# A change to a kernel

A Trainium2 kernel in raw Bass. Each change is traced through the code before it is run; then its result is given, and at the end why.

## The inputs

From the reference program:

~~~python
D_MODEL = 1024
BATCH = 1
SEQ = 512
DEPTH = 1
D_MIX = 2 * D_MODEL
D_POOL = D_MIX // 2
D_MLSTM = D_MIX - D_POOL
POOL_WINDOWS = (2, 4, 8, 16)
N_POOL_GROUPS = len(POOL_WINDOWS)
POOL_GROUP_DIM = D_POOL // N_POOL_GROUPS
N_HEADS = 4
HEAD_DIM = D_MLSTM // N_HEADS
QKV_BLOCK = 4
N_QKV_BLOCKS = D_MLSTM // QKV_BLOCK
CONV_WIDTH = 5
CHUNK = 128
N_DIRS = 2
EPS = 1e-6
NEG_INF = -1e30
DEPTH_2 = 2
N_MIXERS = 2
HEAD_DIM_2 = 64
ROPE_THETA = 10000.0
NORM_EPS = 1e-6
NSA_HEADS = 16
NSA_KV_HEADS = 4
CMP_LEN = 32
CMP_STRIDE = 16
CMP_HIDDEN = 256
SLC_LEN = 64
SLC_TOPK = 16
WIN_LEN = 512
FORCE_BONUS = 1e4
SLC_Q_CHUNK = 16
NSA_IN_DIM = NSA_HEADS * HEAD_DIM_2 + 6 * NSA_KV_HEADS * HEAD_DIM_2 + 3 * NSA_HEADS
SWA_HEADS = 16
SWA_KV_HEADS = 2
SWA_WINDOW = 128
SWA_IN_DIM = SWA_HEADS * HEAD_DIM_2 + 2 * SWA_KV_HEADS * HEAD_DIM_2
Q_BLOCK = 128
D_FF = 2816
CONV_WIDTH_2 = 3
N_A = (DEPTH_2 + 1) // 2
N_B = DEPTH_2 // 2
_drawn_inputs = setup_inputs
def setup_inputs(seed=0):
    out = dict(first_inputs(seed))
    for name, value in second_inputs(seed + 1).items():
        if name != "x":
            out[name + "_2"] = value
    return out
def setup_inputs(seed=0):
    import zlib
    import numpy as np
    out = dict(_drawn_inputs(seed))
    spreads = {}
    factors = {'conv_b': 3.187,
     'nsa_cmp_pe_2': 6.799,
     'nsa_gate_b_2': 3.787,
     'swa_b_qkv_2': 2.982,
     'swa_sinks_2': 59.28,
     'swa_b_o_2': 23.921,
     'ffn_conv_b_2': 3.977,
     'norm_mix_2': 6.056,
     'norm_ffn_2': 2.712,
     'norm_final_2': 7.768}
    for name, (base, spread) in spreads.items():
        noise = np.random.default_rng([zlib.crc32(name.encode()), seed]).standard_normal(out[name].shape)
        drawn = base * np.exp(spread * noise) if base else spread * noise
        out[name] = __import__('jax').numpy.asarray(drawn.astype(out[name].dtype))
    for name, factor in factors.items():
        out[name] = (out[name] * factor).astype(out[name].dtype)
    return out
~~~

## The kernel

This version passes the check below. Parts that the changes do not touch are left out, as marked.

~~~python
from contextlib import ExitStack
import numpy as np
import concourse.bass as bass
from concourse import mybir
F32 = mybir.dt.float32
F32R = mybir.dt.float32r
BF16 = mybir.dt.bfloat16
ALU = mybir.AluOpType
ACT = mybir.ActivationFunctionType
AX = mybir.AxisListType
P = 128
S = 512
NT = S // P
D = 1024
KT = D // P
EPS = 1e-6
HEADS = 4
HD = 256
# ... lines 19 to 23 left out
DH = 64
NG = 4
CMP = 31
CP = 32
# ... lines 28 to 32 left out
SPL = 2
STAGES = [("in", 32), ("wo_pool", 8), ("wo_m", 8), ("nsa", 21), ("nsa_o", 8), ("gu0", 2 * FT),
          ("down0", FT), ("swa", 10), ("swa_o", 8), ("gu1", 2 * FT), ("down1", FT)]
W0, T0, _w, _t = {}, {}, 0, 0
for _name, _n in STAGES:
    W0[_name], T0[_name] = _w, _t
    _w += _n
    _t += 0 if _name.startswith("down") else _n
NW = _w
IN_ORDER = [t for n in range(8) for t in (2 * n, 2 * n + 1, 16 + n)] + list(range(24, 32))
SWA_ORDER = [9, *range(9)]
IN_AT = {t: p for p, t in enumerate(IN_ORDER)}
def stored(w):
# ... lines 46 to 52 stand in the diff
        _ring = [0, 1, 4, 5] if _name == "nsa" and _j < 16 else RING.get(_name, [0, 1])
        BANK.append(_ring[_j % len(_ring)])
        HELD.append(_last.get(BANK[-1], -1))
        _last[BANK[-1]] = len(BANK) - 1
EDGES = ["wo_pool", "wo_m", "nsa_o", "gu0", "swa_o", "gu1"]
LAST_TILE = {"wo_pool": KT - 1, "wo_m": KT - 1, "nsa_o": KT - 1, "gu0": 2 * FT - 1, "swa_o": KT - 1, "gu1": 2 * FT - 1}
GATED = ["nsa", "gu0", "swa", "gu1"]
LEFT = [4, 5, 6, 7, 2, 3, 0, 1]
def x_left(stage, k):
    return (KT - 1) * EDGES.index(stage) + k + 1
def last_in_bank(bank, stage, n):
    return max((T0[stage] + j for j in range(n) if BANK[T0[stage] + j] == bank), default=-1)
XST = [("in", 8), ("wo_pool", 8), ("wo_m", 8), ("nsa", 8), ("gu0", 8), ("down0", FT),
       ("swa", 8), ("gu1", 8), ("down1", FT)]
# ... lines 67 to 70 left out
COLS, _c = {}, 0
for _name, _n in [("g_in", 8), ("g_out", 8), ("pool_scale", 8), ("conv_w", 40), ("conv_b", 8), ("mh", 8),
                  ("skip", 8), ("b_gates", 1), ("g_mix0", 8), ("g_mix1", 8), ("g_ffn0", 8), ("g_ffn1", 8),
                  ("g_fin", 8), ("b_q", 8), ("b_k", 1), ("b_v", 1), ("b_o", 8), ("fcw0", 3 * FT), ("fcw1", 3 * FT),
                  ("fcb0", FT), ("fcb1", FT), ("pe_k", 32), ("pe_v", 32)]:
    COLS[_name] = _c
    _c += _n
# ... lines 78 to 87 stand in the diff
class Steps:
    def __init__(self, eng, sem):
        self.eng, self.sem, self.n, self.off = eng, sem, 0, 0
    def mark(self, ins):
        ins.then_inc(self.sem, 1)
        self.n += 1
        return self.n
    def wait(self, n=None):
        self.eng.wait_ge(self.sem, self.off + (self.n if n is None else n))
def build(nc, a):
    with ExitStack() as ctx:
        def sb(name, shape, dt=F32):
            return ctx.enter_context(nc.sbuf_tensor("sb_" + name, shape, dt))
        def sem(name):
            return ctx.enter_context(nc.semaphore(name))
        R = sb("resid", [P, KT, S])
        XH = sb("x_hi", [P, KT, S], F32R)
        XL = sb("x_lo", [P, KT, S], F32R)
        raw = sb("raw", [P, RAW, KT, P])
        WH = sb("w_hi", [P, SPL, KT, P], F32R)
        WL = sb("w_lo", [P, SPL, KT, P], F32R)
# ... lines 109 to 112 left out
        identb = sb("identb", [P, P], BF16)
        masks = sb("masks", [P, 3, P], BF16)
# ... lines 115 to 117 left out
        PS = ctx.enter_context(nc.psum_tensor("ps", [P, 8, S], F32))
# ... lines 119 to 136 left out
        H = carve(o_u, NT, 1024)
# ... lines 138 to 166 left out
        QN = carve(o + 2048, KT, S)
# ... lines 168 to 218 left out
        tile_split = sem("tile_split")
        tile_used = sem("tile_used")
# ... lines 221 to 255 left out
        s_mm, nmax, p_exp, pt_mm, pt_d, pt_a, w_ready, w_copied, o_mm, o_done, merged = (
            sem(x) for x in ("s_mm", "nmax", "p_exp", "pt_mm", "pt_d", "pt_a", "w_ready", "w_copied",
# ... lines 258 to 264 left out
        def psum(bank, n=S):
            return PS[:, bank, 0:n]
# ... lines 267 to 269 left out
        def _(sp):
# ... lines 271 to 284 left out
            for w in range(RAW, NW):
                if w == RAW:
                    sp.wait_ge(w0_lo, 1)
                else:
                    sp.wait_ge(tile_split, w - RAW)
# ... lines 290 to 295 left out
        def _(pool):
# ... lines 297 to 300 left out
            def attention_out(stage, units, v0, swa):
                pool.wait_ge(tile_used, W0[stage])
# ... lines 303 to 305 left out
                for u in range(groups):
# ... lines 307 to 309 left out
                    pool.wait_ge(o_done, v0 + n * u + 1)
                    if not swa:
                        step.mark(nc.gpsimd.tensor_tensor(t, t, CO[:, c:c + pairs, at], ALU.add))
                        pool.wait_ge(o_done, v0 + 2 * u + 2)
# ... lines 314 to 316 left out
                    for r in range(pairs):
                        step.mark(nc.gpsimd.tensor_copy(XH[:, c + r, at], t[:, r]))
                        step.wait()
                        nc.gpsimd.tensor_tensor(XL[:, c + r, at], t[:, r], XH[:, c + r, at].bitcast(F32), ALU.subtract
                                                ).then_inc(merged, 1)
# ... lines 322 to 326 left out
            for w in range(1, NW):
# ... lines 328 to 331 left out
                for stage in GATED:
                    if w == W0[stage] + 1:
                        pool.wait_ge(xl_ready, X0[stage] + KT)
# ... lines 335 to 339 left out
                nc.gpsimd.tensor_tensor(WL[:, w % SPL], raw[:, w % RAW], WH[:, w % SPL].bitcast(F32), ALU.subtract
                                        ).then_inc(tile_split, 1)
# ... lines 342 to 351 left out
        def _(act):
# ... lines 353 to 359 left out
            def high(w):
# ... lines 361 to 363 left out
                if w >= SPL:
                    act.wait_ge(tile_used, w - SPL + 1)
                nc.scalar.copy(WH[:, w % SPL], raw[:, w % RAW]).then_inc(hi_made, 1)
# ... lines 367 to 374 left out
            def times_gain(ready, gain, behind=None, order=range(KT)):
                for n, k in enumerate(order):
# ... lines 377 to 379 left out
                    nc.scalar.mul(XH[:, k], R[:, k], col(gain, k)).then_inc(xh_ready, 1)
# ... lines 381 to 411 left out
            act.wait_ge(tile_used, W0["wo_pool"])
            for k in range(KT):
                act.wait_ge(yp_ready, k + 1)
                nc.scalar.copy(XH[:, k], SZ[:, k]).then_inc(xh_ready, 1)
            for j in range(KT):
                act.wait_ge(xl_ready, X0["wo_pool"] + j + 1)
# ... lines 418 to 462 left out
            for h in range(HEADS - 1):
# ... lines 464 to 467 left out
                if h == HEADS - 2:
# ... lines 469 to 471 left out
                    for n in range(12):
                        hh = H[:, n % NT, HD * (n // NT):HD * (n // NT + 1)]
                        nc.scalar.activation(hh, hh, ACT.Identity, scale=rv[:, n:n + 1], bias=mb[:, n:n + 1]).then_inc(xhat, 1)
# ... lines 475 to 482 left out
            def gated_high(k):
                if k < KT - 1:
                    act.wait_ge(x_free, x_left("wo_pool", k))
                else:
                    act.wait_ge(tile_used, W0["wo_m"])
                act.wait_ge(*((ym_ready, k + 1) if k < 6 else (yg_ready, k - 5)))
                nc.scalar.copy(XH[:, k], MZ[:, k]).then_inc(xh_ready, 1)
# ... lines 490 to 499 left out
            def two_squares(k):
                act.wait_ge(freed, T0["wo_m"] + k + 1)
# ... lines 502 to 509 left out
            times_gain(lambda k: (freed, T0["wo_m"] + k + 1), "g_mix0", "wo_m")
# ... lines 511 to 520 left out
            def compressed_tokens(tokens):
                for n in tokens:
                    for hh in range(2):
                        half, to = slice(DH * hh, DH * hh + DH), slice(DH * (n % 2), DH * (n % 2) + DH)
                        tok = VC[half].rearrange("p j (c x) -> p j x c", x=CLEN // 2)
                        out = XB[1][to, n // 2].rearrange("p (j h) c -> p h j c", h=2)
                        nc.scalar.activation(out[:, hh, :, 0:CMP], tok[:, :, n % 16, n // 16:n // 16 + CMP], ACT.Identity,
                                             bias=cols[half, COLS["pe_v"] + n:COLS["pe_v"] + n + 1]).then_inc(xv_ready, 1)
            def hidden(kv, n):
                act.wait_ge(hid_mm, n)
                nc.scalar.activation(HID[kv], PS[:, 2 + kv, 0:2 * P].rearrange("p (a b c) -> p a b c", a=2, b=NG),
                                     ACT.Gelu_apprx_tanh).then_inc(hid_ready, 1)
            for j in range(4, 16):
                high(W0["nsa"] + j + 2)
                if j == 4:
                    act.wait_ge(freed, T0["nsa"] + 2)
# ... lines 537 to 571 left out
            high(W0["nsa_o"])
# ... lines 573 to 576 left out
            high(W0["nsa_o"] + 1)
            values_out(2)
            c_tout(2)
            c_out(1)
            values_out(3)
            c_tout(3)
            c_out(2)
            c_out(3)
            def attention(units, v0, swa, last_query=None):
# ... lines 586 to 608 stand in the diff
                def copy_weight(v):
                    c, pairs, m, i = units[v - v0]
                    act.wait_ge(o_mm, v + 1)
                    if v >= 2:
                        act.wait_ge(o_done, v - 1)
                    nc.scalar.copy(WB[:, v % 2, 0:pairs], PS[:, v % 2, 2 * P:2 * P + P * pairs].rearrange("p (r q) -> p r q", q=P)
                                   ).then_inc(w_copied, 1)
                last = v0 + len(units)
                exps(v0)
                for v in range(v0, last):
                    if v + 1 < last:
                        exps(v + 1)
                    if last_query and v == v0:
                        last_query(0)
                    evac(v)
                    if v > v0:
                        copy_weight(v - 1)
                    if last_query and v == v0 + 1:
                        last_query(1)
                copy_weight(last - 1)
            def residual_squares(stage, q):
                done = lambda k: (freed, T0[stage] + k + 1)
                for k in range(KT - 1):
                    high(W0[stage] + k + 2)
                    square(q, k, done)
            def ffn(layer, q):
# ... lines 635 to 643 left out
                def hidden_high(f):
                    act.wait_ge(mid_ready, layer * FT + f + 1)
                    nc.scalar.copy(XH[:, f % 4], MID[:, f]).then_inc(xh_ready, 1)
# ... lines 647 to 656 left out
                for f in range(FT):
# ... lines 658 to 663 left out
                    if f + 4 < FT:
                        act.wait_ge(tile_used, wd + f + 1)
                        hidden_high(f + 4)
            attention(NSA_UNITS, 0, False)
            residual_squares("nsa_o", 3)
            times_gain(lambda k: (freed, T0["nsa_o"] + k + 1), "g_ffn0", "nsa_o")
# ... lines 670 to 682 left out
            def add_bias(j):
                if j == 0:
                    act.wait_ge(freed, T0["swa"] + 1)
                    b, bias = TB[:, 0], col("b_v")
                else:
                    act.wait_ge(q_scaled, j)
                    b, bias = psum(BANK[T0["swa"] + j]), col("b_k") if j == 1 else col("b_q", j - 2)
# ... lines 690 to 707 left out
            attention(SWA_UNITS, len(NSA_UNITS), True, last_query)
            residual_squares("swa_o", 5)
            times_gain(lambda k: (freed, T0["swa_o"] + k + 1), "g_ffn1", "swa_o")
# ... lines 711 to 719 left out
            nc.scalar.activation(tok_std, PS[:, 4:8, 0], ACT.Sqrt, scale=1.0 / D, bias=eps).then_inc(std_ready, 1)
# ... lines 721 to 729 left out
        def _(dve):
            step = Steps(dve, dve_step)
            def split_rest(x, gain, order=range(KT), at=0):
                for n, k in enumerate(order):
                    dve.wait_ge(xh_ready, X0[x] + at + n + 1)
                    nc.vector.scalar_tensor_tensor(XL[:, k], R[:, k], col(gain, k), XH[:, k].bitcast(F32),
# ... lines 736 to 750 left out
            def product(stage, j):
                dve.wait_ge(tile_used, W0[stage] + j + 1)
                return BANK[T0[stage] + j]
            def lo(stage, k, src):
                dve.wait_ge(xh_ready, X0[stage] + k + 1)
                nc.vector.tensor_tensor(XL[:, k], src, XH[:, k].bitcast(F32), ALU.subtract).then_inc(xl_ready, 1)
            def add_residual(stage, bias=None, tiles=range(KT), behind=None):
                for k in tiles:
                    b = product(stage, k)
# ... lines 760 to 769 left out
            nc.vector.tensor_copy(WH[:, 0], raw[:, 0]).then_inc(w0_hi, 1)
            dve.wait_ge(w0_hi, 1)
            nc.vector.tensor_tensor(WL[:, 0], raw[:, 0], WH[:, 0].bitcast(F32), ALU.subtract).then_inc(w0_lo, 1)
# ... lines 773 to 781 left out
            step.mark(nc.vector.memset(U[:, :, US - UPAD:US], 0.0))
            step.wait()
            def set_up(j):
                if j == 1:
                    dve.wait_ge(consts_in, 16 * 13)
                if 1 <= j <= 3:
# ... lines 788 to 794 stand in the diff
                                            ).then_inc(bdt_ready, 1)
                if j == 4:
                    for dst, src in ((identb[:], ident[:]), (masks[:], masks32), (cmask[:], cmask32)):
                        step.mark(nc.vector.tensor_copy(dst, src))
                if j == 5:
                    for p in px:
# ... lines 801 to 836 left out
            def gate_weights():
                step.mark(nc.vector.tensor_tensor(wg, wg, wqkv.rearrange("p n k o -> p (n k o)").unsqueeze(2)
                                                  .broadcast_to([P, 96, 16]), ALU.mult))
                step.wait()
                step.mark(nc.vector.tensor_reduce(wgm[:, :, 0:16], wg.rearrange("p (x o) g -> p x g o", o=4), AX.X, ALU.add))
                step.wait()
                nc.vector.tensor_tensor(wgm[:, 0:8, 0:16], wgm[:, 0:8, 0:16], wgm[:, 8:16, 0:16], ALU.add).then_inc(bd_ready, 1)
            for p, t in enumerate(IN_ORDER[:3 * KT]):
                if t < 8:
                    conv_tile(p, t)
                elif t < 16:
# ... lines 848 to 862 left out
            for j in range(KT):
                lo("wo_pool", j, SZ[:, j])
# ... lines 865 to 871 left out
            step.mark(nc.vector.scalar_tensor_tensor(lf[64:128], PS[64:128, 6, :], 0.0, t[64:128], ALU.min, ALU.subtract))
# ... lines 873 to 876 left out
            nc.vector.tensor_tensor(A[0:64], PS[0:64, 6, :], F[0:64], ALU.subtract).then_inc(a_ready, 1)
# ... lines 878 to 884 left out
            add_residual("wo_pool", tiles=range(2))
            offs = [[0, 512, 896, 1152], [0, 128, 384, 768]]
            def nearest(h):
                for d in range(2):
# ... lines 889 to 891 left out
                    nc.vector.tensor_tensor(WD[:, d], psum(6 + d).rearrange("p (j t) -> p j t", j=NT),
                                            masks[:, d].unsqueeze(1).broadcast_to([P, NT, P]), ALU.add).then_inc(wd_ready, 1)
# ... lines 894 to 943 left out
            add_residual("wo_pool", tiles=range(2, 4))
# ... lines 945 to 958 left out
                    add_residual("wo_pool", tiles=[4 + h])
# ... lines 960 to 966 left out
            for n in range(12, 16):
                hh = H[:, n % NT, HD * (n // NT):HD * (n // NT + 1)]
                nc.vector.tensor_scalar(hh, hh, mv[:, n, 0:1], rv[:, n:n + 1], ALU.subtract, ALU.mult).then_inc(xhat_last, 1)
            add_residual("wo_pool", tiles=[KT - 2])
# ... lines 971 to 981 left out
            add_residual("wo_pool", tiles=[KT - 1])
# ... lines 983 to 1014 left out
            def compressed_tokens(groups):
                pe0 = COLS["pe_k"]
                for g in groups:
                    half = slice(DH * (g % 2), DH * (g % 2) + DH)
# ... lines 1019 to 1043 left out
            def compressed_keys():
                dve.wait_ge(cmp_mm, 1)
                for odd in range(2):
                    q = slice(DH * odd, DH * odd + DH)
                    nc.vector.tensor_copy(BDK[q, :, CP * odd:CP * odd + CP],
                                          PS[q, 2, 2 * P:3 * P].rearrange("p (g o c) -> p g o c", g=2, o=2)[:, :, odd]
                                          ).then_inc(cmp_ready, 1)
            def compressed_values():
                dve.wait_ge(cmp_mm, 2)
                for r in range(4):
                    q = slice(32 * r, 32 * r + 32)
                    nc.vector.tensor_copy(BDV[q, :, r, :], PS[q, 4, 0:2 * P].rearrange("p (g d) -> p g d", g=2)[:, :, 0:DH]
                                          ).then_inc(cmp_ready, 1)
            for n in range(8):
                rotary(psum(product("nsa", 8 + n)), csr, snr, QN[:, n], float(DH) ** -0.5, t0 + 9 + n)
# ... lines 1059 to 1063 left out
            def c_arg(i):
                s_ = PS[:, 2:4, :].rearrange("p a (r c) -> p a r c", c=P)[:, :, :, 0:2 * CP]
# ... lines 1066 to 1069 left out
                for gp in range(2):
                    step.mark(nc.vector.tensor_reduce(cst[:, 0, 8 * gp:8 * gp + 8],
                                                      s_[:, gp].rearrange("p r (o c) -> p r o c", c=CP), AX.X, ALU.max, negate=True))
# ... lines 1073 to 1075 left out
                for gp in range(2):
                    ins = nc.vector.tensor_tensor(
                        SX[i % 2][:, 8 * gp:8 * gp + 8].rearrange("p (r o) c -> p r o c", o=2),
                        s_[:, gp].rearrange("p r (o c) -> p r o c", c=CP),
                        cst[:, 0, 8 * gp:8 * gp + 8].rearrange("p (r o) -> p r o", o=2).unsqueeze(3).broadcast_to([P, 4, 2, CP]),
# ... lines 1081 to 1085 left out
            def c_norm(i):
                dve.wait_ge(cs_exp, i + 1)
                step.mark(nc.vector.tensor_reduce(cst[:, 1], SX[i % 2], AX.X, ALU.add))
# ... lines 1089 to 1097 left out
                nc.vector.tensor_tensor(SX[i % 2], SX[i % 2], cst[:, 2].unsqueeze(2).broadcast_to([P, HQ, CP]), ALU.mult
# ... lines 1099 to 1102 left out
            nc.vector.tensor_copy(HIDR, HID[1].rearrange("p a (g o) c -> p (a g) (o c)", g=2).unsqueeze(2)
                                  .broadcast_to([P, NG, 2, 2 * CP])).then_inc(kv_ready, 1)
# ... lines 1105 to 1111 left out
            nc.vector.tensor_tensor(GT, psum(7).rearrange("p (t x) -> p t x", x=P)[:, :, 0:48],
                                    rows[:, 0:48].unsqueeze(1).broadcast_to([P, NT, 48]), ALU.add).then_inc(gt_raw, 1)
# ... lines 1114 to 1123 left out
            c_norm(3)
            def attention(units, v0, swa, queries=None):
                def maxima(v):
                    c, pairs, m, i = units[v - v0]
                    n = P * pairs * len(key_tiles(i, swa))
                    dve.wait_ge(s_mm, v + 1)
                    b = 2 + 2 * (v % 2)
# ... lines 1131 to 1154 stand in the diff
                    if v >= 2:
                        dve.wait_ge(o_mm, v - 1)
                    if swa:
                        step.mark(nc.vector.tensor_tensor(inv, total, esk[:, v % 4, :, 0:pairs], ALU.add))
                        step.wait()
                        step.mark(nc.vector.reciprocal(inv, inv))
                        step.wait()
# ... lines 1162 to 1169 left out
                def output(v):
                    c, pairs, m, i = units[v - v0]
                    dve.wait_ge(o_mm, v + 1)
                    u = (v - v0) // (1 if swa else 2)
                    if u >= 2:
                        dve.wait_ge(merged, chunks[u - 2])
                    dve.wait_ge(w_copied, v + 1)
                    nc.vector.tensor_tensor(TO[u % 2][m][:, 0:pairs], PS[:, v % 2, 0:P * pairs].rearrange("p (r q) -> p r q", q=P),
                                            WB[:, v % 2, 0:pairs], ALU.mult).then_inc(o_done, 1)
                chunks, done = [], NT * KT if swa else 0
                for c, pairs, m, i in units:
# ... lines 1181 to 1183 left out
                last = v0 + len(units)
                maxima(v0)
                if queries:
                    queries(0)
                maxima(v0 + 1)
                if queries:
                    queries(1)
                evac(v0)
                weight(v0)
                if queries:
                    queries(2)
                for v in range(v0, last):
                    if v + 2 < last:
                        maxima(v + 2)
                    if v + 1 < last:
                        evac(v + 1)
                        weight(v + 1)
                    if v > v0:
                        output(v - 1)
                output(last - 1)
            def ffn(layer):
                st, t0 = f"gu{layer}", T0[f"gu{layer}"]
# ... lines 1206 to 1209 left out
                def rest(f):
                    dve.wait_ge(xh_ready, X0[f"down{layer}"] + f + 1)
                    nc.vector.tensor_tensor(XL[:, f % 4], MID[:, f], XH[:, f % 4].bitcast(F32), ALU.subtract).then_inc(xl_ready, 1)
# ... lines 1213 to 1239 left out
                for n, k in enumerate(LEFT):
                    if n < KT - 1:
                        dve.wait_ge(down_mm, (KT - 1) * layer + n + 1)
                    else:
                        dve.wait_ge(tile_used, W0[f"down{layer}"] + FT)
# ... lines 1245 to 1249 left out
            add_residual("nsa_o", tiles=range(KT - 1), behind=lambda k: k and add_square(3, k))
            split_rest("gu0", "g_ffn0", range(5))
            add_residual("nsa_o", tiles=[KT - 1])
# ... lines 1253 to 1263 left out
            t0 = T0["swa"]
# ... lines 1265 to 1270 left out
            def turned(j):
                dve.wait_ge(qb_ready, j + 1)
                rotary(psum(BANK[t0 + j]), cs, sn, KS[:, 0] if j == 1 else QN[:, j - 2],
# ... lines 1274 to 1286 left out
            attention(SWA_UNITS, len(NSA_UNITS), True, queries)
            add_residual("swa_o", "b_o", tiles=range(KT - 1), behind=lambda k: k and add_square(5, k))
            split_rest("gu1", "g_ffn1", range(5))
            add_residual("swa_o", "b_o", tiles=[KT - 1])
            split_rest("gu1", "g_ffn1", range(5, KT), 5)
# ... lines 1292 to 1306 left out
        def _(pe):
# ... lines 1308 to 1317 left out
            def wait_bank(t):
                if HELD[t] >= 0:
                    pe.wait_ge(freed, HELD[t] + 1)
            def channel_major(stage, j, n):
                w, t = W0[stage] + j, T0[stage] + j
                wait_bank(t)
                pe.wait_ge(*((hi_made, w) if j == 1 and stage in GATED else (tile_split, w)))
                s = w % SPL
                order = LEFT if stage == "swa" else range(KT)
                if j == 0 and stage != "in" and stage not in MERGED:
                    for n_, k in enumerate(order):
                        pe.wait_ge(xh_ready, X0[stage] + n_ + 1)
                        mm(psum(BANK[t]), WH[:, s, k], XH[:, k], start=(n_ == 0), stop=False)
                        mm(psum(BANK[t]), WL[:, s, k], XH[:, k], start=False, stop=False)
                    for n_, k in enumerate(order):
                        pe.wait_ge(xl_ready, X0[stage] + n_ + 1)
                        ins = mm(psum(BANK[t]), WH[:, s, k], XL[:, k], start=False, stop=(n_ == KT - 1))
                    ins.then_inc(tile_used, 1)
                    return
                if j == 1 and stage in GATED:
                    for x in (XH, XL):
                        for k in range(KT):
                            mm(psum(BANK[t]), WH[:, s, k], x[:, k], start=(x is XH and k == 0), stop=False)
                    pe.wait_ge(tile_split, w)
                    for k in range(KT):
                        ins = mm(psum(BANK[t]), WL[:, s, k], XH[:, k], start=False, stop=(k == KT - 1))
# ... lines 1344 to 1352 stand in the diff
                    mm(out, WH[:, s, k], XH[:, k], start=(k == 0), stop=False)
                    mm(out, WH[:, s, k], XL[:, k], start=False, stop=False)
                    ins = mm(out, WL[:, s, k], XH[:, k], start=False, stop=(k == KT - 1))
                    if LAST_TILE.get(stage) == j and k < KT - 1:
                        ins.then_inc(x_free, 1)
                ins.then_inc(tile_used, 1)
            def first_tile():
                pe.wait_ge(w0_hi, 1)
                for k in range(KT):
                    pe.wait_ge(xh_ready, k + 1)
                    mm(psum(BANK[0]), WH[:, 0, k], XH[:, k], start=(k == 0), stop=False)
                    if k == 0:
                        pe.wait_ge(w0_lo, 1)
                    mm(psum(BANK[0]), WL[:, 0, k], XH[:, k], start=False, stop=False)
                    if k >= 1:
                        pe.wait_ge(xl_ready, k)
                        mm(psum(BANK[0]), WH[:, 0, k - 1], XL[:, k - 1], start=False, stop=False)
                pe.wait_ge(xl_ready, KT)
                ins = mm(psum(BANK[0]), WH[:, 0, KT - 1], XL[:, KT - 1], start=False, stop=True)
                ins.then_inc(tile_used, 1)
            def second_tile():
                pe.wait_ge(hi_made, 1)
                for k in range(KT):
                    mm(psum(BANK[1]), WH[:, 1, k], XH[:, k], start=(k == 0), stop=False)
                for k in range(KT):
                    mm(psum(BANK[1]), WH[:, 1, k], XL[:, k], start=False, stop=False)
                pe.wait_ge(tile_split, 1)
# ... lines 1380 to 1387 stand in the diff
                        channel_major(stage, j, n)
                    if j == (2 if stage in ("in", "swa") else 1) and q is not None:
                        two_norms() if q == 2 else norm(q)
                    if stage == "swa" and j == 0:
                        pe.wait_ge(down_added, KT)
                    if stage == "swa" and j == 4:
                        turn_values(10, TB[:, 0], qb_ready, 1, 5)
                    if stage == "nsa" and j in (13, 14):
                        hidden_product(j - 13)
                    if stage == "in" and j in (10, 12):
                        merge_maps(j // 12)
            def hidden_product(kv):
                pe.wait_ge(*((xv_ready, 64) if kv else (xb_ready, 16)))
                pe.wait_ge(consts_in, 16 * 18)
                for ht in range(2):
                    for m in range(16):
                        ins = mm(PS[:, 2 + kv, P * ht:P * (ht + 1)], CW1[kv][:, m, P * ht:P * (ht + 1)],
                                 XB[kv][:, m].rearrange("p g c -> p (g c)"), start=(m == 0), stop=(m == 15))
                ins.then_inc(hid_mm, 1)
            def compressed_values():
                pe.wait_ge(kv_ready, 1)
                pe.wait_ge(freed, T0["nsa"] + 15)
                for gp in range(2):
                    for ht in range(2):
                        ins = mm(PS[:, 4, P * gp:P * (gp + 1)], HIDR[:, 2 * ht + gp].rearrange("p r c -> p (r c)"),
                                 CW2[:, 1, ht], start=(ht == 0), stop=(ht == 1))
                ins.then_inc(cmp_mm, 1)
            def turn_values(n, src, ready, value, bank_free):
# ... lines 1416 to 1418 left out
                for i in range(NT):
                    ins = nc.tensor.transpose(PS[:, 7, P * i:P * (i + 1)], src[:, P * i:P * (i + 1)], ident[:])
# ... lines 1421 to 1429 left out
            def merge_maps(n):
# ... lines 1431 to 1433 left out
                for j in range(4 * n, 4 * n + 4):
                    ins = mm(PS[:, 7, P * (j % 4):P * (j % 4) + P], BDT[1][:, j], BDT[0][:, j], start=True, stop=True)
                ins.then_inc(qk_mm, 1)
            linear("in", 32, 0)
# ... lines 1438 to 1450 left out
            for j in range(KT):
# ... lines 1452 to 1459 left out
                for i in range(NT):
                    ins = mm(PS[:, 5, P * i:P * (i + 1)], U[:, j, UPAD + P * i:UPAD + P * (i + 1)],
                             BD[2][:, j].rearrange("p a b -> p (a b)"), start=True, stop=True)
                ins.then_inc(vt_mm, 1)
                if j % 2 == 1:
                    for q in range(4):
                        n = j - 1 + q // 2
                        ins = mm(PS[32 * q:32 * q + 32, 7, :], wgm[:, 16 * (q % 2) + n], U[:, n, UPAD:UPAD + S] if q % 2 else C[:, n],
# ... lines 1468 to 1491 left out
            def numerators(h):
# ... lines 1493 to 1496 left out
                for i in range(NT):
# ... lines 1498 to 1500 left out
                    for d in range(2):
                        if i == 0:
                            pe.wait_ge(freed, T0["wo_pool"] + (3 + d if h == 0 else min(4 + h, 6)))
# ... lines 1504 to 1523 left out
            pe.wait_ge(freed, T0["wo_pool"] + 2)
            for n, src in ((0, gr[3]), (1, gr[5])):
                for i in range(NT):
                    ins = nc.tensor.transpose(PS[:, 1, 64 * (4 * n + i):64 * (4 * n + i) + 64], src[0:64, P * i:P * (i + 1)],
                                              ident[0:64, 0:64])
            ins.then_inc(cols_mm, 1)
            channel_major("wo_pool", 2, KT)
            pe.wait_ge(acol_ready, 1)
            channel_major("wo_pool", 3, KT)
            for h in range(HEADS - 1):
# ... lines 1534 to 1536 left out
                if h < HEADS - 2:
                    pe.wait_ge(fwd_out, NT * (h + 1))
                    pe.wait_ge(bwd_out, NT * (h + 1))
                    channel_major("wo_pool", 4 + h, KT)
# ... lines 1541 to 1545 left out
            channel_major("wo_pool", KT - 2, KT)
            for j in range(2, 6):
                turn_head(j)
            channel_major("wo_pool", KT - 1, KT)
# ... lines 1550 to 1552 left out
            linear("wo_m")
            linear("nsa", 16, 2)
            pe.wait_ge(hid_ready, 1)
            for ht in range(2):
                ins = mm(PS[:, 2, 2 * P:3 * P], CW2[:, 0, ht], HID[0][:, ht].rearrange("p g c -> p (g c)"), start=(ht == 0), stop=(ht == 1))
            ins.then_inc(cmp_mm, 1)
            channel_major("nsa", 16, 21)
            compressed_values()
            def c_scores(i):
                if i == 0:
                    pe.wait_ge(freed, T0["nsa"] + 16)
# ... lines 1564 to 1566 left out
                for gp in range(2):
                    mm(psum(2 + gp).rearrange("p (r c) -> p r c", c=P), identb[:],
                       cmask[:, i].unsqueeze(1).broadcast_to([P, 4, P]), start=True, stop=False)
                    for r in range(4):
                        ins = mm(PS[:, 2 + gp, P * r:P * (r + 1)], QN[:, 4 * gp + r, P * i:P * (i + 1)], BDK[:, gp],
                                 start=False, stop=(r == 3))
                ins.then_inc(cs_mm, 1)
            def c_turn(i):
# ... lines 1575 to 1577 left out
                for n in range(4):
                    ins = nc.tensor.transpose(PS[:, 6, P * n:P * (n + 1)],
                                              SX[i % 2][:, 4 * n:4 * n + 4].rearrange("p r c -> p (r c)"), ident[:])
                ins.then_inc(cs_t, 1)
            def c_out(i):
                pe.wait_ge(cs_tout, i + 1)
                pe.wait_ge(cmp_ready, 6)
                for c in range(KT):
# ... lines 1586 to 1588 left out
                    ins = mm(PS[:, 4 + gp, P * r:P * (r + 1)], BDV[:, gp, 2 * (c % 2):2 * (c % 2) + 2].rearrange("p r d -> p (r d)"),
# ... lines 1590 to 1592 left out
            t0 = T0["nsa"]
            c_scores(0)
            channel_major("nsa", 17, 21)
            turn_values(0, TS, freed, t0 + 17, 0)
            c_scores(1)
            channel_major("nsa", 18, 21)
# ... lines 1599 to 1602 left out
            channel_major("nsa", 19, 21)
# ... lines 1604 to 1607 left out
            channel_major("nsa", 20, 21)
            turn_values(3, TM, freed, t0 + 20, 3)
            c_out(1)
            c_turn(2)
            turn_values(4, TS, freed, t0 + 21, 4)
            c_out(2)
            c_turn(3)
            def last_chunk():
                c_out(3)
# ... lines 1617 to 1655 stand in the diff
                    pe.wait_ge(pt_a, v + 1)
                    if v >= 2:
                        pe.wait_ge(o_done, v - 1)
                    pe.wait_ge(w_ready, v + 1)
                    for r in range(pairs):
                        nc.tensor.transpose(PS[:, v % 2, P * (2 + r):P * (3 + r)], WN[:, v % 2, r], ident[:])
                    js = key_tiles(i, swa)
                    V = (VS, VW)[m]
                    for n, j in enumerate(js):
                        for hh in range(2):
                            g = hh if swa else 2 * (c // 4) + hh
                            pt = PT_[:, v % 2, hh, 0:P * pairs * len(js)].rearrange("p (r j q) -> p j r q", r=pairs, q=P)
                            ins = mm(PS[DH * hh:DH * hh + DH, v % 2, 0:P * pairs].rearrange("p (r q) -> p r q", q=P), V[:, j, g],
                                     pt[:, n], start=(n == 0), stop=(n == len(js) - 1))
                    ins.then_inc(o_mm, 1)
                last = v0 + len(units)
                score(v0)
                if lead:
                    lead()
                score(v0 + 1)
                if last_tile:
                    last_tile()
                    pe.wait_ge(freed, T0["swa"] + 8)
                    pe.wait_ge(tok_out, 5)
                turn(v0)
# ... lines 1681 to 1691 stand in the diff
                wd, xd = W0[sd], X0[sd]
                linear(st, 2 * FT, q)
                order = sorted(range(KT), key=lambda k: last_in_bank(k, st, 2 * FT))
                for f in range(FT):
                    s, x = (wd + f) % SPL, f % 4
                    pe.wait_ge(tile_split, wd + f)
                    pe.wait_ge(xh_ready, xd + f + 1)
                    if f == 0:
                        for k in order:
                            if last_in_bank(k, st, 2 * FT) >= 0:
                                pe.wait_ge(freed, last_in_bank(k, st, 2 * FT) + 1)
                            mm(psum(k), WH[:, s, k], XH[:, x], start=True, stop=False)
                            mm(psum(k), WL[:, s, k], XH[:, x], start=False, stop=False)
                        pe.wait_ge(xl_ready, xd + 1)
                        for k in order:
                            ins = mm(psum(k), WH[:, s, k], XL[:, x], start=False, stop=False)
                        ins.then_inc(tile_used, 1)
                        continue
                    pe.wait_ge(xl_ready, xd + f + 1)
                    for n, k in enumerate(LEFT if f == FT - 1 else range(KT)):
                        mm(psum(k), WH[:, s, k], XH[:, x], start=False, stop=False)
                        mm(psum(k), WH[:, s, k], XL[:, x], start=False, stop=False)
                        ins = mm(psum(k), WL[:, s, k], XH[:, x], start=False, stop=(f == FT - 1))
                        if f == FT - 1 and n < KT - 1:
# ... lines 1716 to 1730 stand in the diff
                pe.wait_ge(*((sq_pairs, n + 1) if n < 2 else (sq_acc, 7 * 6 + 3)))
                for i in range(NT):
                    ins = mm(PS[:, 4 + i, 0:1], squares[:, P * i:P * (i + 1)], ones[:, 0:1], start=(n == 0), stop=(n == 2))
            ins.then_inc(sq_sum, 1)
            pe.wait_ge(rstd_ready, 7)
            pe.wait_ge(down_added, 2 * KT)
            for bank in (2, 3):
                for i in range(NT):
                    ins = nc.tensor.transpose(PS[:, bank, P * i:P * (i + 1)], tok_rstd[:, i:i + 1].broadcast_to([P, P]), ident[:])
# ... lines 1740 to 1747 left out
def _constants():
    r, c = np.arange(P)[:, None], np.arange(P)[None, :]
    low = np.float32(-1e30)
    masks = np.stack([np.where(m, np.float32(0), low) for m in (c >= r, c <= r, c > r)], 1)
    pos = np.arange(S)
    end = np.arange(CP) * 16 + CLEN - 1
    cm = np.where((end[None, :] <= pos[:, None]) & (np.arange(CP)[None, :] < CMP), np.float32(0), low)
# ... lines 1755 to 1770 left out
    return {
        "ident": np.eye(P, dtype=np.float32),
        "masks": masks, "cmask": cmask,
        "invc": np.ascontiguousarray(np.broadcast_to(invc, (P, 4, S))),
# ... lines 1775 to 1777 left out
def _layout(i):
# ... lines 1779 to 1781 left out
    head_nsa = [(2 * (c // 4) + hh) * 4 + c % 4 for c in range(8) for hh in range(2)]
    head_swa = [hh * 8 + c for c in range(8) for hh in range(2)]
# ... lines 1784 to 1793 left out
    swa = np.concatenate([sw[:, HQ * DH:HQ * DH + P][:, k2], sw[:, :HQ * DH][:, rot(head_swa)], sw[:, HQ * DH + P:]], 1)
# ... lines 1795 to 1846 left out
~~~

## The check

Each version is built for the chip and then run in the instruction-level simulator with its race detector on. The run must end, and the outputs must be finite and agree with the reference within bounds. A version can fail by a data race, a semaphore race, a deadlock, NaN or inf, wrong values, a read of memory that it has not written, or a refusal by the build. The simulator fills memory that was never written with NaN and refuses most reads of bytes that still belong to an earlier tile. The race detector takes semaphore waits and drains, with what follows from them, as order. Queue order serves between TensorE's matmuls and transposes, except in the row-tile case below; on another engine it does not order a compute instruction's write after an earlier compute instruction's read, whatever the distance. It also counts as data races, when nothing orders them, two engines on one PSUM bank and 32-partition quadrant, reads included; two matmuls from different row tiles of one tiling mode into one bank and quadrant; and two Pool instructions in which different Q7 cores both read or both write the same 16 partitions, the cores being counted from each operand's start partition. A wait on an engine's compute instruction covers its earlier compute instructions. Most reads of SBUF or PSUM bytes last written under another tensor's name are refused, padding included.

## Change 1, to the kernel above

~~~diff
--- before.py
+++ after.py
@@ -46,7 +46,7 @@
     if 0 <= w - W0["swa"] < len(SWA_ORDER):
         return W0["swa"] + SWA_ORDER[w - W0["swa"]]
     return IN_ORDER[w] if w < len(IN_ORDER) else w
-RING = {"wo_pool": [0, 1, 0, 1, 0, 1, 2, 3], "in": [0, 1, 2, 3, 4, 5, 6], "gu0": [0, 1, 2, 3, 4, 5], "gu1": [0, 1, 2, 3, 4, 5], "swa": [4, 5, 2, 3, 0, 1, 4, 6, 0, 1]}
+RING = {"nsa_o": [2, 3, 0, 1], "swa_o": [2, 3, 0, 1], "wo_pool": [0, 1, 0, 1, 0, 1, 2, 3], "in": [0, 1, 2, 3, 4, 5, 6], "gu0": [0, 1, 2, 3, 4, 5], "gu1": [0, 1, 2, 3, 4, 5], "swa": [4, 5, 2, 3, 0, 1, 4, 6, 0, 1]}
 BANK, HELD, _last = [], [], {}
 for _name, _n in STAGES:
     for _j in range(0 if _name.startswith("down") else _n):
@@ -78,10 +78,13 @@
 NCOL = _c
 NROW = 64
 MERGED = {"nsa_o": 3 * KT, "swa_o": NT * KT + 3 * KT}
+MERGED_PARTS = {"nsa_o": (6, 7), "swa_o": (2, 6)}
 TURNED = [6, 7, 4, 5, 0, 1, 6, 7]
 NSA_UNITS = [(c, 1 if i >= 2 else 2, m, i) for i in range(NT) for c in range(0, 8, 1 if i >= 2 else 2) for m in range(2)]
 SWA_UNITS = ([(c, 2, 0, i) for i in range(2) for c in range(0, 6, 2)] + [(6, 2, 0, i) for i in range(2)]
              + [(c, 2, 0, i) for i in range(2, NT) for c in range(0, 8, 2)])
+def maxima_done(v):
+    return 2 * v + 2 if v < len(NSA_UNITS) else len(NSA_UNITS) + v + 1
 def key_tiles(i, swa):
     return range(max(i - 1, 0), i + 1) if swa else range(i + 1)
 OUT_DVE = 6
@@ -586,23 +589,23 @@
                 def exps(v):
                     c, pairs, m, i = units[v - v0]
                     n = P * len(key_tiles(i, swa))
-                    act.wait_ge(nmax, v + 1)
                     if v >= 2:
-                        act.wait_ge(pt_mm, v - 1)
+                        act.wait_ge(pt_mm, 2 * (v - 1))
                     if swa:
                         act.wait_ge(qb_raw, v - v0 + 1)
                         nc.scalar.activation(esk[:, v % 4], ske[:, v % 4], ACT.Exp)
                     for hh in range(2):
+                        act.wait_ge(nmax, maxima_done(v) if swa else 2 * v + hh + 1)
                         for r in range(pairs):
                             ins = nc.scalar.activation(PE_[:, v % 2, hh, n * r:n * (r + 1)],
                                                        PS[:, 2 + 2 * (v % 2) + hh, n * r:n * (r + 1)], ACT.Exp,
                                                        bias=nmr[:, v % 4, hh, r:r + 1],
                                                        accum_out=sums[:, v % 4, hh, r:r + 1])
-                    ins.then_inc(p_exp, 1)
+                        ins.then_inc(p_exp, 1)
                 def evac(v):
                     c, pairs, m, i = units[v - v0]
                     n = P * pairs * len(key_tiles(i, swa))
-                    act.wait_ge(pt_mm, v + 1)
+                    act.wait_ge(pt_mm, 2 * v + 2)
                     if v >= 2:
                         act.wait_ge(o_mm, v - 1)
                     nc.scalar.copy(PT_[:, v % 2, 1, 0:n], psum(7, n)).then_inc(pt_a, 1)
@@ -788,7 +791,7 @@
                     nc.vector.tensor_tensor(
                         BD[j - 1], wqkv[:, j - 1].unsqueeze(2).broadcast_to([P, KT, 32, 4]),
                         bdm.unsqueeze(1).unsqueeze(3).broadcast_to([P, KT, 32, 4]), ALU.mult).then_inc(bd_ready, 1)
-                if j == 4:
+                if j == 3:
                     dve.wait_ge(bd_ready, 2)
                     for n in range(2):
                         nc.vector.transpose(BDT[n].rearrange("p k c -> p (k c)"), BD[n].rearrange("p k a b -> p (k a b)")
@@ -1131,24 +1134,25 @@
                     s_ = PS[:, b:b + 2, 0:n].rearrange("p h (r n) -> p h r n", r=pairs)
                     low = nmr[:, v % 4, :, 0:pairs]
                     if not swa:
-                        nc.vector.tensor_reduce(low, s_, AX.X, ALU.max, negate=True).then_inc(nmax, 1)
+                        for hh in range(2):
+                            nc.vector.tensor_reduce(low[:, hh], s_[:, hh], AX.X, ALU.max, negate=True).then_inc(nmax, 1)
                         return
                     sink = nsk.rearrange("p (a b) -> p a b", a=2)[:, :, c:c + pairs]
                     step.mark(nc.vector.tensor_reduce(nmx[:, v % 4, :, 0:pairs], s_, AX.X, ALU.max, negate=True))
                     step.wait()
                     nc.vector.tensor_tensor(low, nmx[:, v % 4, :, 0:pairs], sink, ALU.min).then_inc(nmax, 1)
-                    dve.wait_ge(nmax, v + 1)
+                    dve.wait_ge(nmax, maxima_done(v))
                     nc.vector.tensor_tensor(ske[:, v % 4, :, 0:pairs], low, sink, ALU.subtract).then_inc(qb_raw, 1)
                 def evac(v):
                     c, pairs, m, i = units[v - v0]
                     n = P * pairs * len(key_tiles(i, swa))
-                    dve.wait_ge(pt_mm, v + 1)
+                    dve.wait_ge(pt_mm, 2 * v + 1)
                     if v >= 2:
                         dve.wait_ge(o_mm, v - 1)
                     nc.vector.tensor_copy(PT_[:, v % 2, 0, 0:n], psum(6, n)).then_inc(pt_d, 1)
                 def weight(v):
                     c, pairs, m, i = units[v - v0]
-                    dve.wait_ge(p_exp, v + 1)
+                    dve.wait_ge(p_exp, 2 * v + 2)
                     total, inv = sums[:, v % 4, :, 0:pairs], tot[:, :, 0:pairs]
                     out = WN[:, v % 2, 0:pairs].rearrange("p r (h d) -> p h r d", d=DH)
                     spread = lambda x: x.unsqueeze(3).broadcast_to([P, 2, pairs, DH])
@@ -1344,9 +1348,7 @@
                     ins.then_inc(tile_used, 1)
                     return
                 for k in range(KT):
-                    if j == 0 and stage in MERGED:
-                        pe.wait_ge(merged, MERGED[stage] + k + 1)
-                    elif j == 0:
+                    if j == 0:
                         pe.wait_ge(xh_ready, X0[stage] + k + 1)
                         pe.wait_ge(xl_ready, X0[stage] + k + 1)
                     out = psum(BANK[t])
@@ -1380,8 +1382,20 @@
                 for k in range(KT):
                     ins = mm(psum(BANK[1]), WL[:, 1, k], XH[:, k], start=False, stop=(k == KT - 1))
                 ins.then_inc(tile_used, 1)
-            def linear(stage, n=KT, q=None):
-                for j in range(n):
+            def merged_part(stage, j, ks):
+                w, t = W0[stage] + j, T0[stage] + j
+                if ks[0] == 0:
+                    wait_bank(t)
+                    pe.wait_ge(tile_split, w)
+                for k in ks:
+                    pe.wait_ge(merged, MERGED[stage] + k + 1)
+                    mm(psum(BANK[t]), WH[:, w % SPL, k], XH[:, k], start=(k == 0), stop=False)
+                    mm(psum(BANK[t]), WH[:, w % SPL, k], XL[:, k], start=False, stop=False)
+                    ins = mm(psum(BANK[t]), WL[:, w % SPL, k], XH[:, k], start=False, stop=(k == KT - 1))
+                if ks[-1] == KT - 1:
+                    ins.then_inc(tile_used, 1)
+            def linear(stage, n=KT, q=None, first=0):
+                for j in range(first, n):
                     if stage == "in" and j < 2:
                         second_tile() if j else first_tile()
                     else:
@@ -1617,39 +1631,39 @@
                 pe.wait_ge(tok_out, 4)
                 pe.wait_ge(cs_out, 8)
                 pe.wait_ge(freed, T0["nsa_o"])
-            def attention(units, v0, swa, lead=None, last_tile=None):
+            def attention(stage, units, v0, swa, lead=None, last_tile=None):
                 def score(v):
                     c, pairs, m, i = units[v - v0]
                     js = key_tiles(i, swa)
                     n, k0 = P * len(js), P * js[0]
                     K = KS[:, 0] if swa else (KS, KW)[m][:, c // 4]
                     if v - v0 >= 2 or v >= 2 and not swa:
-                        pe.wait_ge(p_exp, v - 1)
+                        pe.wait_ge(p_exp, 2 * (v - 1))
                     if swa:
                         pe.wait_ge(freed, T0["swa"] + 2 + c + pairs)
                     if swa and v == v0 + 1:
                         pe.wait_ge(freed, T0["swa"] + 7)
+                    s_ = [PS[:, 2 + 2 * (v % 2) + hh, 0:n * pairs].rearrange("p (r n) -> p r n", r=pairs) for hh in range(2)]
                     for r in range(pairs):
-                        s_ = [PS[:, 2 + 2 * (v % 2) + hh, n * r:n * (r + 1)] for hh in range(2)]
                         for hh in range(2):
                             half = slice(DH * hh, DH * hh + DH)
-                            mm(s_[hh], QN[half, c + r, P * i:P * (i + 1)], K[half, k0:k0 + n], start=True, stop=False)
-                        for hh in range(2):
-                            if swa and i >= 1:
-                                mm(s_[hh][:, 0:P], identb[:], masks[:, 2], start=False, stop=False)
-                            ins = mm(s_[hh][:, n - P:n], identb[:], masks[:, 1], start=False, stop=True)
+                            mm(s_[hh][:, r], QN[half, c + r, P * i:P * (i + 1)], K[half, k0:k0 + n], start=(r == 0), stop=False)
+                    masked = lambda x: masks[:, x].unsqueeze(1).broadcast_to([P, pairs, P])
+                    for hh in range(2):
+                        if swa and i >= 1:
+                            mm(s_[hh][:, :, 0:P], identb[:], masked(2), start=False, stop=False)
+                        ins = mm(s_[hh][:, :, n - P:n], identb[:], masked(1), start=False, stop=True)
                     ins.then_inc(s_mm, 1)
                 def turn(v):
                     c, pairs, m, i = units[v - v0]
-                    pe.wait_ge(p_exp, v + 1)
-                    if v >= 1:
-                        pe.wait_ge(pt_d, v)
-                        pe.wait_ge(pt_a, v)
                     for hh in range(2):
+                        pe.wait_ge(p_exp, 2 * v + hh + 1)
+                        if v >= 1:
+                            pe.wait_ge(pt_a if hh else pt_d, v)
                         for n in range(pairs * len(key_tiles(i, swa))):
                             ins = nc.tensor.transpose(PS[:, 6 + hh, P * n:P * (n + 1)], PE_[:, v % 2, hh, P * n:P * (n + 1)],
                                                       ident[:])
-                    ins.then_inc(pt_mm, 1)
+                        ins.then_inc(pt_mm, 1)
                 def output(v):
                     c, pairs, m, i = units[v - v0]
                     pe.wait_ge(pt_d, v + 1)
@@ -1681,11 +1695,19 @@
                 for v in range(v0, last):
                     if v + 2 < last:
                         score(v + 2)
+                    if v + 2 == last:
+                        pe.wait_ge(p_exp, 2 * (last - 1))
+                        merged_part(stage, 0, range(MERGED_PARTS[stage][0]))
                     if v + 1 < last:
                         turn(v + 1)
                     if last_tile and v < v0 + 2:
                         pe.wait_ge(freed, T0["swa"] + 9 + v - v0)
                     output(v)
+                early, most = MERGED_PARTS[stage]
+                merged_part(stage, 0, range(early, most))
+                merged_part(stage, 1, range(most))
+                merged_part(stage, 0, range(most, KT))
+                merged_part(stage, 1, range(most, KT))
             def ffn(layer, q):
                 st, sd = f"gu{layer}", f"down{layer}"
                 w0, t0, x0 = W0[st], T0[st], X0[st]
@@ -1716,15 +1738,15 @@
                             ins.then_inc(down_mm, 1)
                     ins.then_inc(tile_used, 1)
             pe.wait_ge(cs_arg, NT)
-            attention(NSA_UNITS, 0, False, last_chunk)
+            attention("nsa_o", NSA_UNITS, 0, False, last_chunk)
             pe.wait_ge(o_done, len(NSA_UNITS))
-            linear("nsa_o")
+            linear("nsa_o", first=2)
             ffn(0, 3)
             pe.wait_ge(down_added, 1)
             linear("swa", 9, 4)
-            attention(SWA_UNITS, len(NSA_UNITS), True, None, lambda: channel_major("swa", 9, 10))
+            attention("swa_o", SWA_UNITS, len(NSA_UNITS), True, None, lambda: channel_major("swa", 9, 10))
             pe.wait_ge(o_done, len(NSA_UNITS) + len(SWA_UNITS))
-            linear("swa_o")
+            linear("swa_o", first=2)
             ffn(1, 5)
             pe.wait_ge(down_added, KT + 4)
             for n, squares in enumerate((SQ6[0], SQ6[2], RMS)):
~~~

### Trace

1. Hunks in order.
 - RING: nsa_o and swa_o go from banks 0,1 to 2,3,0,1; HELD is recomputed.
 - MERGED_PARTS and `maxima_done(v)` are new.
 - ACT `exps`/`evac`: `nmax`, `pt_mm` and `p_exp` are counted per half.
 - `set_up`: the BDT transposes move from j==4 to j==3.
 - DVE `maxima`/`evac`/`weight`: one reduce per half, new counts.
 - `channel_major`: the `merged` wait is gone; `merged_part` is new; `linear` gains `first`.
 - PE `score`: one start per bank, masks broadcast over pairs. `turn`: waits and increments per half.
 - PE `attention`: output-projection tiles 0 and 1 are woven into the tail.
 - Call sites: `stage` is passed, and `first=2`.

2. Sizes. NSA_UNITS: i=0,1 give 4·2=8 each, i=2,3 give 16 each, so 48. SWA_UNITS: 6+2+8=16. For NSA `last`=48; for SWA v0=48 and `last`=64. Both are even, so unit `last-2` is even (score banks 2,3) and unit `last-1` is odd (banks 4,5).

3. nmax. An NSA unit gives two increments, so unit v ends at 2v+2 and the total is 96. SWA unit 48 gives the 97th; `maxima_done(48)` = 48+48+1 = 97, and `maxima_done(63)` = 112 = 96+16. NSA `exps` waits 2v+hh+1. Can ACT read the first half's bank while DVE reduces the second? ACT is in bank 2+2(v%2) and DVE in the next one, so they are separate banks. `low[:, hh]` is [P, pairs] and `s_[:, hh]` is [P, pairs, n], a legal reduction. All increments come from DVE, in queue order.

4. The esk activation now precedes the `nmax` wait. It reads `ske`, whose writer increments `qb_raw`, and `act.wait_ge(qb_raw, v - v0 + 1)` stays in front. That writer waits `maxima_done(v)` on DVE and comes after the nmax instruction, so the dropped early wait ordered nothing more for esk.

5. p_exp and pt_mm: two per unit, from ACT alone and PE alone.
 - `score(v)` waits 2(v-1), covering units through v-2, the last owner of its banks. DVE's reads of those banks precede the exps through `nmax`.
 - `weight(v)` waits 2v+2, so both halves of `sums` are done.
 - `turn` hh=0 waits 2v+1 and `pt_d` v: DVE has emptied bank 6 of unit v-1. hh=1 waits 2v+2 and `pt_a` v for bank 7.
 - DVE `evac` waits 2v+1 and reads bank 6 while PE writes bank 7. ACT `evac` waits 2v+2.
 - `exps(v)` waits 2(v-1), so PE_ slot v%2 has been read for both halves of v-2.
 Every printed consumer was rescaled. The deadline for v=0 is 1, then 2; for v=63 it is 127, then 128.

6. score. Does r=1 with start=False add onto an older unit's scores? `start=(r == 0)` clears the written bits of the whole 2 KiB bank over the written quadrants, as the Trainium skill's PSUM page states. Columns of r=1 then find clear bits and overwrite, and set them; the mask matmuls add on set bits. Widths: i=1 has n=256, pairs 2, 512 columns; i=3 NSA has n=512, pairs 1; SWA at most 256·2. All fit one bank. The two halves come from row tiles 0 and 64 but go to different banks, and r=0 and r=1 of one half share a row tile. The masked moving operand is the broadcast form `c_scores` uses, with equal output shape [P, pairs, P]. The values agree.

7. BDT at j==3. By j=3 the BD[0] and BD[1] products have incremented `bd_ready` twice, and BD[2] increments it again just before. `dve.wait_ge(bd_ready, 2)` covers both transposed inputs, since DVE is strict FIFO and the increments are in order. The bytes under BDT are carved in unprinted lines; nothing printed shows another owner between j=3 and j=4.

8. Early part, bank 2. At v = last-2, PE first waits `p_exp` 2·(last-1): 94 for NSA, 126 for SWA, so unit last-2 has had its exps and bank 2 has no reader left. No later score touches banks 2 or 3. `wait_bank` asks HELD: for nsa_o bank 2 it is wo_pool tile 6, for swa_o swa tile 2, both long freed. Bank 3 for tile 1 is covered by the same p_exp wait.

9. Can the early `merged` waits deadlock? NSA: MERGED is 24 and i=3 units are 32+2c+m. k=5 needs units through 43, o_done 44. PE at v=46 has issued output(45). DVE reaches output(43) in its trip 44, after maxima(46), evac(45) and weight(45); score(46) and turn(45) were issued in PE's trip 44. ACT's copy_weight(43) is in its trip 44, after exps(45) and evac(44). All reachable. k=6 would need output(45), which DVE issues after evac(47), waiting on turn(47) not yet issued; the limit 6 avoids exactly that.

10. SWA: MERGED is 56; the last four units 60 to 63 are c=0,2,4,6 of i=3, two merges each. k=0,1 need o_done 61. DVE's output(60) is in trip 61 after maxima(63), evac(62), weight(62); PE issued score(63) and turn(62) in its trip 61. Reachable. The limit 2 is right, since unit 61's output would follow evac(63). After the loop, k up to 5 needs unit 62 and k=6,7 unit 63, with output(63) already issued. Merges for earlier i precede the 57th, so all 512 columns of XH[:,k] are present.

11. Weight tiles. The early part waits `tile_split` W0 while PE has output(last-2) still to issue. If Pool split tile W0 only after `attention_out`, this would hang. The line that calls `attention_out` is left out. ACT prints `high(W0["nsa_o"])` and `high(W0["nsa_o"] + 1)` before NSA attention, and `residual_squares` starts at `W0[stage] + k + 2`, so both slots are meant to be filled ahead. Tile 1's split is waited for only after all outputs are issued, so it cannot block them. No printed line makes a cycle.

12. Order of tile counts. merged_part(0) ends and increments `tile_used` before merged_part(1) ends, so DVE's `product` counts hold. For W0 even or odd, tiles 0 and 1 occupy the two distinct WH slots, neither reloaded before its `tile_used`. Tile 0's group stays open across transposes and output matmuls, but those write banks 0,1,6,7, so no start clears bank 2's bits. k=0 carries start and k=7 stop in each group.

13. Tiles 2 to 7. `pe.wait_ge(o_done, 48)` or 64 still stands before `linear(first=2)`. j=2 goes to bank 0 and j=3 to bank 1, whose last readers are DVE's `output` and ACT's `copy_weight`; `output` waits `w_copied`, so o_done covers both. j=4 in bank 2 waits HELD, its tile-0 freed count. gu0 and gu1 take the recomputed HELD values. Tile 7 still reaches `channel_major` and its x_free increments. The norm banks are in unprinted lines.

14. Weighing: every counted semaphore matches, score accumulation is sound, and both early limits sit just short of deadlock. The riskiest new access is the bank 2 write at v = last-2, closed by `pe.wait_ge(p_exp, 2 * (last - 1))`; the remaining doubt is Pool's unprinted order of tile W0 against `attention_out`. The version is expected to pass.

Verdict before the run: it passes the check (chance of passing: 80 in 100).

### Result

The version passed the check. It also gave the right result on a Trainium2 chip.

## Why change 1 passed

A near version deadlocked:

~~~text
DeadlockException: Deadlock detected!
simulate(): machine quiescent with 29 timeline(s) still parked — deadlock:
  core 0 I-1203: parked on SemWait { wait: SyncWait { sync_type: semaphore, id: 213, ant_name: Some("o_done"), wait_mode: sem_ge_imm, wait_value: Some(62), wait_reg: None }, receive_overhead_ns: 35 }
  core 0 I-13444: parked on SemWait { wait: SyncWait { sync_type: semaphore, id: 214, ant_name: Some("merged"), wait_mode: sem_ge_imm, wait_value: Some(59), wait_reg: None }, receive_overhead_ns: 29 }
[cut]
~~~

From that version to this one:

~~~diff
--- before.py
+++ after.py
@@ -79,5 +79,5 @@
 NROW = 64
 MERGED = {"nsa_o": 3 * KT, "swa_o": NT * KT + 3 * KT}
-MERGED_PARTS = {"nsa_o": (6, 7), "swa_o": (4, 6)}
+MERGED_PARTS = {"nsa_o": (6, 7), "swa_o": (2, 6)}
 TURNED = [6, 7, 4, 5, 0, 1, 6, 7]
 NSA_UNITS = [(c, 1 if i >= 2 else 2, m, i) for i in range(NT) for c in range(0, 8, 1 if i >= 2 else 2) for m in range(2)]
~~~

The change could most easily have broken at the early part of the output projection, which PE issues at v = last-2, before `turn(last-1)`. In SWA that is v = 62. `MERGED["swa_o"]` is 32+24 = 56, and units 60 to 63 (c = 0, 2, 4, 6 of i = 3) give two merges each.

With `(2, 6)` PE waits for `merged` 57 and 58, which need only unit 60. DVE issues `output(60)` in trip 61, behind `evac(62)`, and `turn(62)` was already issued.

With `(4, 6)` PE also waits at k = 2 for 56+2+1 = 59, the message's second line. That needs unit 61, so `o_done` 62, the first line (the waiter is likely Pool's `pool.wait_ge(o_done, v0 + n * u + 1)` at u = 13). DVE issues `output(61)` only after `evac(63)`, which needs `pt_mm` 127 from `turn(63)`. That stands behind the parked PE instruction, so the cycle closes. The two ends are named by the message; the middle is read from the code.

The deciding rule comes from the code: a wait placed in an in-order queue must not need anything later in that queue. The new bank 2 write is kept safe by `pe.wait_ge(p_exp, 2 * (last - 1))`.

The trace in hindsight. The forecast was right. Step 10 decided it: the limit 2 holds "since unit 61's output would follow evac(63)", exactly the cycle the near version ran into. Step 9's reading for NSA, that k = 6 would need `output(45)` behind `evac(47)`, follows from the code; that variant was not run. Step 11 rested on left-out lines for Pool's split of tile W0 against `attention_out`, steps 7 and 13 for the BDT bytes and the norm banks. The pass settles those doubts for the simulator, and the correct chip result agrees.

To carry over. When projection work is woven into an attention loop's tail, trace for each early wait the last unit it needs through every engine's trip order, and check that none of that chain needs an instruction still behind the wait on the same queue.
